# A change to a kernel

A Trainium2 kernel in Tile. Each change is traced through the code before it is run; then its result is given, and at the end why.

## The inputs

From the reference program:

~~~python
D_MODEL = 1024
BATCH = 1
SEQ = 1024
DEPTH = 2
LRU_WIDTH = D_MODEL
LRU_BLOCKS = 8
LRU_BLOCK = LRU_WIDTH // LRU_BLOCKS
CONV_WIDTH = 4
LRU_C = 8.0
HEAD_DIM = 64
N_Q_HEADS = D_MODEL // HEAD_DIM
N_KV_HEADS = 2
GQA_GROUP = N_Q_HEADS // N_KV_HEADS
ATTN_WIDTH = N_Q_HEADS * HEAD_DIM
KV_WIDTH = N_KV_HEADS * HEAD_DIM
WINDOW = 128
REL_BUCKETS = 32
REL_MAX_DIST = 128
CHUNK = 128
GMLP_WIDTH = 2 * D_MODEL
GMLP_GROUPS = 8
GMLP_GROUP_DIM = GMLP_WIDTH // GMLP_GROUPS
EPS = 1e-6
N_EVEN = (DEPTH + 1) // 2
N_ODD = DEPTH // 2
IN_A_SPLITS = (LRU_WIDTH, LRU_WIDTH, ATTN_WIDTH, KV_WIDTH, KV_WIDTH, ATTN_WIDTH)
IN_A_WIDTH = sum(IN_A_SPLITS)
OUT_A_WIDTH = LRU_WIDTH + ATTN_WIDTH
IN_C_WIDTH = 3 * GMLP_WIDTH
kernel_name = "hybrid_rglru_swa_sink_chunked_gmlp"
~~~

The reference program's inputs, by name, type and shape:

~~~text
x: float32 [1, 1024, 1024]
norm_a: float32 [1, 1024]
w_in_a: float32 [1, 1024, 4352]
conv_w: float32 [1, 4, 1024]
conv_b: float32 [1, 1024]
gate_a_w: float32 [1, 8, 128, 128]
gate_a_b: float32 [1, 1024]
gate_x_w: float32 [1, 8, 128, 128]
gate_x_b: float32 [1, 1024]
lru_lambda: float32 [1, 1024]
q_norm_g: float32 [1, 64]
k_norm_g: float32 [1, 64]
sinks: float32 [1, 16]
w_out_a: float32 [1, 2048, 1024]
rel_bias: float32 [32, 16]
norm_c: float32 [1, 1024]
w_in_c: float32 [1, 1024, 6144]
ln_v_g: float32 [1, 2048]
ln_v_b: float32 [1, 2048]
spatial_w: float32 [1, 8, 128, 128]
spatial_b: float32 [1, 8, 128]
w_out_c: float32 [1, 2048, 1024]
~~~

## The kernel

This version passes the check below. Parts that the changes do not touch are left out, as marked.

~~~python
import math
from contextlib import ExitStack
import numpy as np
import concourse.bass as bass
import concourse.tile as tile
from concourse import mybir
from concourse.masks import make_identity
from concourse._compat import with_exitstack
F32 = mybir.dt.float32
F32R = mybir.dt.float32r
AF = mybir.ActivationFunctionType
ALU = mybir.AluOpType
AX = mybir.AxisListType
ET = mybir.EngineType
P = 128
S = 1024
D = 1024
# ... lines 18 to 43 left out
def trunk_kernel(
    ctx, tc, x, norm_a, w_in_a, conv_w, conv_b, gate_a_w, gate_a_b, gate_x_w, gate_x_b,
    lru_lambda, q_norm_g, k_norm_g, sinks, w_out_a, rel_bias, norm_c, w_in_c, ln_v_g,
    ln_v_b, spatial_w, spatial_b, w_out_c, onehot, out,
):
    nc = tc.nc
    ctx.enter_context(tc.manual_schedule(engines={ET.PE}))
    w_in_a, w_out_a, w_in_c, w_out_c = w_in_a[0], w_out_a[0], w_in_c[0], w_out_c[0]
    x, out = x[0], out[0]
    const = ctx.enter_context(tc.tile_pool(name="const", bufs=1))
    big = ctx.enter_context(tc.tile_pool(name="big", bufs=16))
    wpool = ctx.enter_context(tc.tile_pool(name="wpool", bufs=5))
    rawpool = ctx.enter_context(tc.tile_pool(name="rawpool", bufs=2))
    ps = ctx.enter_context(tc.tile_pool(name="ps", bufs=8, space=bass.MemoryType.PSUM))
    dram = ctx.enter_context(tc.tile_pool(name="dram", bufs=1, space=bass.MemoryType.DRAM))
    def bank(name):
        return ps.tile([P, 512], F32, tag="p", name=name)
    def big_tile(dt, name):
        return big.tile([P, 2048], dt, tag="m", name=name)
    specs = []
    index = {}
    def add_spec(key, src):
        index[key] = len(specs)
        specs.append(src)
    def cols_k4(w, kh, c0):
        return w[kh * 512:(kh + 1) * 512, c0:c0 + 256].rearrange("(k p) c -> p k c", p=P)
    def cols_k8(w, c0):
        return w[:, c0:c0 + P].rearrange("(k p) c -> p k c", p=P)
    def cols_k2(w, r0, c0):
        return w[r0:r0 + 256, c0:c0 + 512].rearrange("(k p) c -> p k c", p=P)
    for kh in range(2):
        add_spec(("kv", kh), cols_k4(w_in_a, kh, C_K))
# ... lines 76 to 91 left out
            raws[j] = rawpool.tile([P, specs[j].shape[1], specs[j].shape[2]], F32, tag="raw", name=f"raw{j}")
            nc.sync.dma_start(out=raws[j], in_=specs[j])
    def load_weights(i, prefetch=True):
        for j in range(len(wtiles), min(i, last_spec[0]) + 1):
            fetch_weights(j)
            hi = wpool.tile(list(raws[j].shape), F32R, tag="wh", name=f"wh{j}")
# ... lines 98 to 100 left out
            wtiles.append((hi, lo))
# ... lines 102 to 107 left out
    def mm3(acc, lh, ll, rh, rl, first, last, shared=False):
        nc.tensor.matmul(acc, lhsT=lh, rhs=rh, start=first, stop=False, skip_group_check=shared)
        nc.tensor.matmul(acc, lhsT=lh, rhs=rl, start=False, stop=False, skip_group_check=shared)
        nc.tensor.matmul(acc, lhsT=ll, rhs=rh, start=False, stop=last, skip_group_check=shared)
# ... lines 112 to 119 left out
    def power_rsqrt(dst, mean, width, name):
        m = small.tile([P, width], F32, tag="rsq", name=name)
        nc.vector.tensor_scalar(out=m, in0=mean[0], scalar1=mean[1], scalar2=EPS, op0=ALU.mult, op1=ALU.add)
        nc.gpsimd.tensor_tensor(out=dst, in0=m, in1=half_neg[:, :width], op=ALU.pow)
    small = ctx.enter_context(tc.tile_pool(name="small", bufs=4))
    def norm_rs(xt, t, pool):
        xs = pool.tile([P, D], F32, tag="x4k", name=f"nxs{t}", bufs=3)
        ss = small.tile([P, 1], F32, tag="nss", name=f"nss{t}")
        nc.scalar.activation(out=xs, in_=xt, func=AF.Square, accum_out=ss)
        rs = small.tile([P, 1], F32, tag="nrs", name=f"nrs{t}")
        power_rsqrt(rs, (ss, 1.0 / D), 1, f"nm{t}")
        return xs, rs
    def norm_mul(xt, xs, rs, gain, parts=1):
        n = D // parts
        for i in range(parts):
            sl = slice(i * n, (i + 1) * n)
            nc.vector.scalar_tensor_tensor(out=xs[:, sl], in0=xt[:, sl], scalar=rs, in1=gain[:, sl],
                                           op0=ALU.mult, op1=ALU.mult)
    def h_tiles(tag):
        return [[[big_tile(F32R, f"{tag}{part}{i}{j}").rearrange("p (k s) -> p k s", k=4) for j in range(2)]
# ... lines 140 to 142 left out
    def norm_transpose(xs, name, hh, hl, t):
        for i in range(2):
            pt = bank(f"pt{name}_{i}")
            for k in range(4):
                nc.tensor.transpose(pt[:, k * P:(k + 1) * P], xs[:, (4 * i + k) * P:(4 * i + k + 1) * P], ident)
# ... lines 148 to 154 left out
        wh, wl = weight(*key)
# ... lines 156 to 169 left out
    pre = p0.enter_context(tc.tile_pool(name="pre", bufs=1, reuse_waits="tile"))
    xps = {}
    def load_x(t):
        if t % 2 == 0:
            xps[t // 2] = big_tile(F32, f"xp{t // 2}").rearrange("p (t c) -> p t c", t=2)
# ... lines 175 to 189 left out
    kt = [big_tile(F32R, f"kt{h}").rearrange("p (r s) -> p r s", r=2) for h in range(NKV)]
    v_tiles = [big_tile(F32R, f"vt{i}")[:, :1536].rearrange("p (b h c) -> p b h c", b=4, h=NKV) for i in range(2)]
    def kv_pass(t, w_part, h_part, first, last):
        if first:
            kst[t] = bank(f"pk{t}")
        hs = (hh, hl)[h_part]
        for kh in range(2):
            w = weight("kv", kh)[w_part]
            for k in range(4):
                kk = kh * 4 + k
                nc.tensor.matmul(kst[t][:, :256], lhsT=h_at(hs, kk, t * P, P), rhs=w[:, k, :],
                                 start=first and kk == 0, stop=last and kk == 7)
    def kv_raw(t):
        kraw = pre.tile([P, 256], F32, tag="kraw", name=f"kraw{t}", bufs=2)
# ... lines 204 to 207 left out
        sq = pre.tile([P, P], F32, tag="ksq", name=f"ksq{t}", bufs=2)
        nc.vector.tensor_tensor(out=sq, in0=kraw[:, :P], in1=kraw[:, :P], op=ALU.mult)
        ss = small.tile([P, 2], F32, tag="kss", name=f"kss{t}")
        nc.vector.tensor_reduce(out=ss, in_=sq.rearrange("p (h d) -> p h d", d=HD), axis=AX.X, op=ALU.add)
# ... lines 212 to 215 left out
    def k_norm(t):
        kraw, rs = kst[t]
        kn = pre.tile([P, 2, HD], F32, tag="kn", name=f"kn{t}", bufs=2)
# ... lines 219 to 221 left out
        ks_h = pre.tile([P, 2, 2, HD], F32R, tag="ks_h", name=f"ks_h{t}", bufs=2)
        ks_l = pre.tile([P, 2, 2, HD], F32R, tag="ks_l", name=f"ks_l{t}", bufs=2)
# ... lines 224 to 226 left out
    def k_transpose(t, ks_h, ks_l):
        pt = bank(f"pkt{t}")
        for h in range(2):
            for r, ks in enumerate((ks_h, ks_l)):
# ... lines 231 to 235 left out
    def col(r0, n):
        return cols[:, r0 + n:r0 + n + 1]
# ... lines 238 to 241 left out
    def load_consts():
# ... lines 243 to 245 left out
        for r0, src in ((R_CONV_B, conv_b), (R_GAB, gate_a_b), (R_GXB, gate_x_b), (R_LAM, lru_lambda)):
            nc.sync.dma_start(out=rows[r0:r0 + 8, :], in_=src[0].rearrange("(k p) -> k p", p=P))
# ... lines 248 to 259 left out
    yb = [None] * 4
    def gb_step(c, f, half, khalf):
        if yb[c] is None:
            yb[c] = big_tile(F32, f"yb{c}").rearrange("p (f s) -> p f s", f=2)
        if khalf == 0:
            gb_acc[0] = bank(f"gb{c}_{f}_{half}")
        acc = gb_acc[0]
        proj_stationary_w(acc, ("gb", 2 * c + f), hh, hl, half * 512, khalf * 4, khalf * 4 + 4)
        return (yb[c][:, f, half * 512:(half + 1) * 512], acc) if khalf == 1 else None
    def gb_silu(c):
        nc.scalar.activation(out=yb[c], in_=yb[c], func=AF.Silu)
    def gb_part(c, f, half):
        for kh in range(2):
            evac = gb_step(c, f, half, kh)
        nc.scalar.copy(out=evac[0], in_=evac[1])
    def decay_consts():
        lam = cols[:, R_LAM:R_LAM + 8]
        sp = [const.tile([P, 8], F32, name=f"sp{i}") for i in range(5)]
        tt, stt, tsc = nc.vector.tensor_tensor, nc.vector.scalar_tensor_tensor, nc.vector.tensor_scalar
        tsc(out=sp[0], in0=lam, scalar1=-1.0, scalar2=None, op0=ALU.mult)
        tt(out=sp[1], in0=sp[0], in1=lam, op=ALU.max)
        nc.vector.memset(sp[2], math.exp(-1.0))
        nc.gpsimd.tensor_tensor(out=sp[2], in0=sp[2], in1=sp[1], op=ALU.pow)
        tsc(out=sp[3], in0=sp[2], scalar1=2.0, scalar2=None, op0=ALU.add)
        nc.vector.reciprocal(out=sp[3], in_=sp[3])
        tt(out=sp[2], in0=sp[2], in1=sp[3], op=ALU.mult)
        tt(out=sp[3], in0=sp[2], in1=sp[2], op=ALU.mult)
        tsc(out=sp[4], in0=sp[3], scalar1=1.0 / 17.0, scalar2=None, op0=ALU.mult)
        for i in range(15, 1, -2):
            stt(out=sp[4], in0=sp[4], scalar=1.0 / i, in1=sp[3], op0=ALU.add, op1=ALU.mult)
        stt(out=sp[4], in0=sp[4], scalar=1.0, in1=sp[2], op0=ALU.add, op1=ALU.mult)
        tsc(out=sp[0], in0=sp[0], scalar1=0.0, scalar2=None, op0=ALU.max)
        stt(out=sp[4], in0=sp[4], scalar=2.0, in1=sp[0], op0=ALU.mult, op1=ALU.add)
        tsc(out=c_full, in0=sp[4], scalar1=-8.0, scalar2=None, op0=ALU.mult)
        tsc(out=c_half, in0=sp[4], scalar1=-4.0, scalar2=None, op0=ALU.mult)
# ... lines 295 to 298 left out
    def mul_next(t):
        if t < NT:
            norm_mul(xts[t], *xsr[t], gain_a, parts=2 if t < 2 else 1)
# ... lines 302 to 352 left out
    at = p1.enter_context(tc.tile_pool(name="at", bufs=2, reuse_waits="tile"))
    units = [(c, b) for c in range(4) for b in range(NT)]
    state = [dict() for _ in units]
# ... lines 356 to 365 left out
    def q_step(hc, j):
        c, half = divmod(hc, 2)
        p, kh = divmod(j, 2)
        if kh == 0:
            q_state["acc"] = bank(f"pq{hc}_{p}")
        proj_stationary_w(q_state["acc"], ("q", c, p), hh, hl, half * 512, kh * 4, kh * 4 + 4)
        return kh == 1
    def q_parts(hc, p):
# ... lines 374 to 379 left out
        sq = at.tile([P, 4, P], F32, tag="sq", name=f"sq{hc}_{p}", bufs=1)
# ... lines 381 to 387 left out
    def q_stats(hc, p, sq):
        acc = bank(f"st{hc}_{p}")
        for b in range(4):
            nc.tensor.matmul(acc[:, 2 * b:2 * b + 2], lhsT=sq[:, b, :], rhs=pair_ones, start=True, stop=True)
        m = small.tile([P, 8], F32, tag="qm", name=f"qm{hc}_{p}", bufs=2)
        rs = small.tile([P, 8], F32, tag="qrs", name=f"qrs{hc}_{p}", bufs=5)
        rms = small.tile([P, 8], F32, tag="qrms", name=f"qrms{hc}_{p}", bufs=5)
        nc.vector.tensor_scalar(out=m, in0=acc[:, :8], scalar1=1.0 / HD, scalar2=EPS, op0=ALU.mult, op1=ALU.add)
        nc.gpsimd.tensor_tensor(out=rs, in0=m, in1=half_neg, op=ALU.pow)
        nc.gpsimd.tensor_tensor(out=rms, in0=m, in1=rs, op=ALU.mult)
        q_state[hc][1].append((rs, rms))
# ... lines 399 to 407 left out
    def att_s(u):
        c, b = units[u]
        st = state[u]
        kv = c // 2
        e, k0 = st["e"], st["k0"]
# ... lines 413 to 418 left out
        for hp in range(2):
            acc = bank(f"ps{u}_{hp}")
# ... lines 421 to 426 left out
            for j in range(2):
                h = 2 * hp + j
                nc.vector.tensor_tensor_reduce(
                    out=e[:, h, k0:256], in0=acc[:, j * 256:j * 256 + kw], in1=e[:, h, k0:256],
                    scale=rs[:, 2 * (b % 4) + j:2 * (b % 4) + j + 1],
                    scalar=sink_bc[:, 4 * c + h:4 * c + h + 1], op0=ALU.add, op1=ALU.max,
# ... lines 433 to 436 left out
        nc.vector.tensor_tensor(out=es, in0=sink_bc[:, 4 * c:4 * c + 4], in1=nm, op=ALU.add)
        st["nm"], st["sums"], st["es"] = nm, sums, es
    def att_exp(u):
        st = state[u]
        e = st["e"][:, :, st["k0"]:256]
        for h in range(4):
            nc.scalar.activation(out=e[:, h], in_=e[:, h], func=AF.Exp,
                                 bias=st["nm"][:, h:h + 1], accum_out=st["sums"][:, h:h + 1])
        nc.scalar.activation(out=st["es"], in_=st["es"], func=AF.Exp)
    def att_scale(u):
        st = state[u]
        e = st["e"][:, :, st["k0"]:256]
        den = small.tile([P, 4], F32, tag="den", name=f"den{u}")
        nc.vector.tensor_tensor(out=den, in0=st["sums"], in1=st["es"], op=ALU.add)
# ... lines 451 to 453 left out
    def att_pt(u):
        c, b = units[u]
        st = state[u]
        st["ph"], st["pl"] = [None, None], [None, None]
        for half in range(0 if b else 1, 2):
            pt = bank(f"ppt{u}_{half}")
            for h in range(4):
                nc.tensor.transpose(pt[:, h * P:(h + 1) * P], st["e"][:, h, half * P:(half + 1) * P], ident)
            ph = at.tile([P, 2, 2, P], F32R, tag=f"ph{half}", name=f"ph{u}_{half}", bufs=1)
            pl = at.tile([P, 2, 2, P], F32R, tag=f"pl{half}", name=f"pl{u}_{half}", bufs=1)
# ... lines 464 to 466 left out
            st["ph"][half], st["pl"][half] = ph, pl
    def att_pv(u):
        c, b = units[u]
        st = state[u]
# ... lines 471 to 473 left out
        for par in range(2):
            o = acc[:, par * 256:(par + 1) * 256]
            for n, half in enumerate(halves):
                blk = b - 1 + half
                vt = v_tiles[blk // 4][:, blk % 4, kv, par * HD:par * HD + P]
                ph = st["ph"][half][:, par].rearrange("p j s -> p (j s)")
                pl = st["pl"][half][:, par].rearrange("p j s -> p (j s)")
# ... lines 481 to 485 left out
        st["acc"], st["ot"] = acc, ot
    def att_out(u):
        c, b = units[u]
        acc, ot = state[u]["acc"], state[u]["ot"]
        nc.vector.tensor_tensor(out=ot[0:HD, :], in0=acc[0:HD, 0:256], in1=ot[0:HD, :], op=ALU.add)
        nc.vector.tensor_tensor(out=ot[HD:P, :], in0=acc[HD:P, 256:512], in1=ot[HD:P, :], op=ALU.add)
        y = yb[c][:, :, b * P:(b + 1) * P]
# ... lines 493 to 496 left out
    def mix_a_part(n, kind, half, khalf):
        if khalf == 0:
            mix_acc[n, kind, half] = bank(f"{kind}{n}_{half}")
        proj_stationary_w(mix_acc[n, kind, half], (kind, n), hh, hl, half * 512, khalf * 4, khalf * 4 + 4)
    def mix_a_product(n, kind):
        for half in range(2):
            for kh in range(2):
                mix_a_part(n, kind, half, kh)
    def mix_a_first(b):
        if b == 0:
            za0[0] = big_tile(F32, "za0").rearrange("p (i s) -> p i s", i=2)
        i, half, kh = b // 4, (b // 2) % 2, b % 2
        mix_a_part(0, ("za", "ga")[i], half, kh)
        return (za0[0][:, i, half * 512:(half + 1) * 512], mix_acc[0, ("za", "ga")[i], half]) if kh else None
# ... lines 511 to 521 left out
    for t in range(NU + 2):
        c, b = divmod(t, NT)
# ... lines 524 to 539 left out
            gb_silu(c)
        if new:
            evac = gb_step(c + 1, b // 4, (b // 2) % 2, b % 2) if c < 3 else mix_a_first(b)
        else:
            for kh in range(2):
                mix_a_part(1, "ga", t - NU, kh)
        if 1 <= t <= NU:
            att_scale(t - 1)
        if new and b in SPLIT_STEPS:
            load_weights(SPLIT_STEPS[b] + 4 * c)
        if q_done:
            q_stats(hc, j // 2, q_parts(hc, j // 2))
        if evac:
            nc.scalar.copy(out=evac[0], in_=evac[1])
        if t >= 2:
            att_pv(t - 2)
        if new:
            att_s(t)
        if t >= 2:
            att_out(t - 2)
    manual.__exit__(None, None, None)
    p1.close()
    def load_x1(src, tiles):
        for i in range(len(tiles), len(tiles) + 2):
            xt = big_tile(F32, "x1").rearrange("p (t c) -> p t c", t=2)
            nc.sync.dma_start(out=xt, in_=src[i * 256:(i + 1) * 256, :].rearrange("(t p) c -> p t c", p=P))
            tiles.append(xt)
    def split_a(hi, lo, src):
        hi, lo = [part.rearrange("p (k s) -> p k s", k=2) for part in (hi, lo)]
        nc.scalar.copy(out=hi, in_=src)
        nc.vector.tensor_tensor(out=lo, in0=src, in1=hi.bitcast(F32), op=ALU.subtract)
        return hi, lo
    def split_b(src, name):
        hi = wpool.tile([P, 2, 512], F32R, tag="wh", name=f"wh_{name}")
        lo = wpool.tile([P, 2, 512], F32R, tag="wl", name=f"wl_{name}")
        nc.scalar.copy(out=hi, in_=src)
        nc.vector.tensor_tensor(out=lo, in0=src, in1=hi.bitcast(F32), op=ALU.subtract)
        return hi, lo
    def load_quarter(alloc, w, r0, nh):
        ts = []
        for j in range(2):
            ts.append(alloc(j))
            nc.sync.dma_start(out=ts[j], in_=cols_k2(w, r0 + 256 * j, nh * 512))
        return ts
    def raw_quarter(w, r0, nh, name):
        return load_quarter(lambda j: rawpool.tile([P, 2, 512], F32, tag="raw", name=f"{name}{j}"), w, r0, nh)
    def winograd(acc_tiles, pool_of, w, parts, b11, b21, first_a, done, after):
# ... lines 587 to 649 stand in the diff
                    pa.append(first_a)
                else:
                    parts_tile = big_tile(F32R, f"wa{s}_{j}")
                    pa.append(split_a(parts_tile[:, :1024], parts_tile[:, 1024:], src_a[j]))
                pb.append(split_b(src_b[j], f"w{s}_{j}"))
            return pa, pb
# ... lines 656 to 671 stand in the diff
                [(j, m) for j in range(2) for m in range(4)]
            for j, m in order:
# ... lines 674 to 686 stand in the diff
    ahead[0] = 4
    ya = [None] * 4
    p3 = ExitStack()
    ma = p3.enter_context(tc.tile_pool(name="ma", bufs=1, reuse_waits="tile"))
    def mix_a_conv(n):
        if n == 0:
            z = za0[0][:, 0, :]
        else:
            z = ma.tile([P, S], F32, tag="z", name=f"z{n}")
            for h in range(2):
                nc.scalar.copy(out=z[:, h * 512:(h + 1) * 512], in_=mix_acc[n, "za", h])
        xa = ma.tile([P, S], F32, tag="xa", name=f"xa{n}", bufs=2)
        nc.scalar.activation(out=xa, in_=z, func=AF.Identity, scale=col(R_CONV_W + 24, n), bias=col(R_CONV_B, n))
        for d in range(1, 4):
            nc.vector.scalar_tensor_tensor(out=xa[:, d:], in0=z[:, :S - d], scalar=col(R_CONV_W + 8 * (3 - d), n),
                                           in1=xa[:, d:], op0=ALU.mult, op1=ALU.add)
        return xa
    def mix_a_split(n, xa):
        xh = ma.tile([P, S], F32R, tag="xh", name=f"xh{n}")
        xl = ma.tile([P, S], F32R, tag="xl", name=f"xl{n}")
        nc.scalar.copy(out=xh, in_=xa)
        nc.vector.tensor_tensor(out=xl, in0=xa, in1=xh.bitcast(F32), op=ALU.subtract)
        return xa, xh, xl
    def mix_a_silu(n):
        sg = ma.tile([P, S], F32, tag="sg", name=f"sg{n}")
        if n % 2 == 0:
            ya[n // 2] = big_tile(F32, f"ya{n // 2}").rearrange("p (f s) -> p f s", f=2)
        y = ya[n // 2][:, n % 2, :]
        for h in range(2):
            sl = slice(h * 512, (h + 1) * 512)
            ga = mix_acc[n, "ga", h] if n else za0[0][:, 1, sl]
            nc.scalar.activation(out=sg[:, sl], in_=ga, func=AF.Sigmoid)
            nc.vector.tensor_tensor(out=y[:, sl], in0=ga, in1=sg[:, sl], op=ALU.mult)
        return y
    def mix_a_gates(n, xa, xh, xl):
        gr = ma.tile([P, 2, P], F32, tag="gr", name=f"gr{n}")
        nc.sync.dma_start(out=gr[:, 0, :], in_=gate_a_w[0, n])
        nc.sync.dma_start(out=gr[:, 1, :], in_=gate_x_w[0, n])
        gh = ma.tile([P, 2, P], F32R, tag="gh", name=f"gh{n}")
        gl = ma.tile([P, 2, P], F32R, tag="gl", name=f"gl{n}")
        nc.scalar.copy(out=gh, in_=gr)
        nc.vector.tensor_tensor(out=gl, in0=gr, in1=gh.bitcast(F32), op=ALU.subtract)
        r = ma.tile([P, S], F32, tag="r", name=f"r{n}", bufs=2)
        it = ma.tile([P, S], F32, tag="it", name=f"it{n}")
        for j, (dst, brow) in enumerate(((r, R_GAB), (it, R_GXB))):
            for h in range(2):
                sl = slice(h * 512, (h + 1) * 512)
                acc = bank(f"gt{n}_{j}_{h}")
                mm3(acc, gh[:, j, :], gl[:, j, :], xh[:, sl], xl[:, sl], True, True)
                nc.scalar.activation(out=dst[:, sl], in_=acc, func=AF.Sigmoid, bias=col(brow, n))
        return r, it, xa
    def mix_a_scan(n, r, it, xa):
# ... lines 739 to 741 left out
        nc.vector.scalar_tensor_tensor(out=em, in0=r, scalar=1.0, in1=em, op0=ALU.add, op1=ALU.mult)
        nc.gpsimd.tensor_tensor(out=it, in0=it, in1=xa, op=ALU.mult)
        nc.vector.scalar_tensor_tensor(out=r, in0=em, scalar=2.0, in1=em, op0=ALU.add, op1=ALU.mult)
        nc.scalar.activation(out=r, in_=r, func=AF.Sqrt, scale=-1.0)
        nc.vector.tensor_scalar(out=em, in0=em, scalar1=1.0, scalar2=None, op0=ALU.add)
        nc.vector.tensor_tensor(out=it, in0=it, in1=r, op=ALU.mult)
        nc.vector.tensor_tensor_scan(out=r, data0=em, data1=it, initial=0.0, op0=ALU.mult, op1=ALU.add)
# ... lines 749 to 756 left out
    ys = [mix_a_silu(0)]
    conv = mix_a_conv(1)
    manual.__exit__(None, None, None)
    ys.append(mix_a_silu(1))
    gates = mix_a_gates(0, *split)
    split = mix_a_split(1, conv)
    mix_a_out(ys[0], mix_a_scan(0, *gates))
# ... lines 764 to 767 left out
    mix_a_out(ys[1], mix_a_scan(1, *gates))
# ... lines 769 to 783 left out
    b11 = raw_quarter(w_out_a, 1024, 0, "rawa")
    first = split_a(ma.tile([P, S], F32R, tag="xh", name="first_a0"), ma.tile([P, S], F32R, tag="xl", name="first_a1"),
                    yb[0][:, :, 0:512])
    mix_a_product(7, "ga")
    mix_a_out(mix_a_silu(7), r)
    p3.close()
    p4 = ExitStack()
    late = {"po": p4.enter_context(tc.tile_pool(name="po", bufs=1, reuse_waits="tile"))}
    h1h, h1l = [[None] * 2 for _ in range(2)], [[None] * 2 for _ in range(2)]
    st_all = const.tile([P, NT, 8, 6], F32, name="st_all")
    def v_stats(t, g, src):
        for i in range(2):
            nc.vector.bn_stats(out=st_all[:, t, g + i, :], in_=src[:, i * 256:(i + 1) * 256])
    def v_tile(t):
        acc = bank(f"v0_{t}")
        for k in range(8):
            wh, wl = weight("v", k // 2)
            mm3(acc, h_at(h1h, k, t * P, P), h_at(h1l, k, t * P, P), wh[:, k % 2, :], wl[:, k % 2, :],
                k == 0, k == 7)
        vst = late["vp"].tile([P, 1024], F32, tag="vst", name=f"vst{t}", bufs=4)[:, :512]
        nc.scalar.copy(out=vst, in_=acc)
        v_stats(t, 0, acc)
        nc.sync.dma_start(out=vdram[0:2, :, t, :].rearrange("g p c -> p g c"),
                          in_=vst.rearrange("p (g c) -> p g c", g=2))
    def x1_row(t):
        return x1[t // 2][:, t % 2, :]
    def norm_c_transpose(t):
        for hs, part in ((h1h, "h"), (h1l, "l")):
            for i in range(2):
                if hs[i][t // 4] is None:
                    hs[i][t // 4] = big_tile(F32R, f"g{part}{i}{t // 4}").rearrange("p (k s) -> p k s", k=4)
        norm_transpose(x1_row(t), f"c{t}", h1h, h1l, t)
    def x1_done(t, nh, dst):
        if nh == 1 - t // 4:
            xt = x1_row(t)
            nc.sync.dma_start(out=x1dram[t * P:(t + 1) * P, :], in_=xt)
            _, rs = norm_rs(xt, f"c{t}", late["po"])
            norm_mul(xt, xt, rs, late["gain_c"])
    def out_a_after(s, j, m):
        if s == 0 and j == 0 and m == 0:
            load_x1(x, x1)
        if s == 7 and (j, m) == (0, 0):
            late["gain_c"] = late["po"].tile([P, D], F32, tag="gain_c", name="gain_c")
            nc.sync.dma_start(out=late["gain_c"], in_=rows_bc(norm_c[0], D))
        if s == 12 and j == 1 and m in (1, 3):
            norm_c_transpose(m // 2)
        if s == 13 and j == 1 and m in (0, 1):
            norm_c_transpose(2 + m)
    b21_tile = big_tile(F32, "b21").rearrange("p (j k s) -> p j k s", j=2, k=2)
# ... lines 833 to 839 stand in the diff
    late["vp"] = p5.enter_context(tc.tile_pool(name="vp", bufs=1, reuse_waits="tile"))
    for t in range(4):
        v_tile(t)
        norm_c_transpose(4 + t)
    (b11, b12), (b21, b22) = [[(h1h[i][j], h1l[i][j]) for j in range(2)] for i in range(2)]
    tsum = [[big_tile(F32R, f"t{i}{part}").rearrange("p (k s) -> p k s", k=4) for part in "hl"] for i in range(4)]
    whole = {}
    def token_sum(i):
        if i == 0:
            tiles = [late["vp"].tile([P, 2, 512], F32, tag=f"vsum{j}", name=f"t0w{j}") for j in range(2)]
            whole[0] = [tiles[k // 2][:, k % 2, :] for k in range(4)]
        elif i == 1:
            whole[1] = [late["vp"].tile([P, 512], F32, tag="sum", name=f"t1w{k}", bufs=4) for k in range(4)]
        p, q = ((b12, b11), (b22, 0), (b22, b12), (b21, 1))[i]
        for k in range(4):
            eng = nc.vector if k % 2 == 0 else nc.gpsimd
            dst = whole[i % 2][k]
            ph, pl = [part[:, k, :].bitcast(F32) for part in p]
            if i % 2 == 0:
                qh, ql = [part[:, k, :].bitcast(F32) for part in q]
                eng.tensor_tensor(out=dst, in0=ph, in1=qh, op=ALU.subtract)
                eng.tensor_tensor(out=dst, in0=dst, in1=pl, op=ALU.add)
                eng.tensor_tensor(out=dst, in0=dst, in1=ql, op=ALU.subtract)
            else:
                eng.tensor_tensor(out=dst, in0=pl, in1=whole[q][k], op=ALU.subtract)
                eng.tensor_tensor(out=dst, in0=dst, in1=ph, op=ALU.add)
    def token_sum_split(i):
        for k in range(4):
            hi, lo = [part[:, k, :] for part in tsum[i]]
            nc.scalar.copy(out=hi, in_=whole[i % 2][k])
            nc.vector.tensor_tensor(out=lo, in0=whole[i % 2][k], in1=hi.bitcast(F32), op=ALU.subtract)
    def v_operands(vc):
        raw = []
        for d in range(2):
            for kh in range(2):
                pool, tag = (late["vp"], f"raw{kh}") if d else (rawpool, "raw")
                raw.append(pool.tile([P, 4, 256], F32, tag=tag, name=f"rawv{vc}_{d}{kh}"))
                nc.sync.dma_start(out=raw[-1], in_=cols_k4(w_in_c, kh, GW + vc * 512 + d * 256))
        a11, a12, a21, a22 = raw
        sums, ops = [], []
        def make(i):
            if i == 2:
                sums.extend(late["vp"].tile([P, 4, 256], F32, tag=f"vsum{j}", name=f"vs{vc}_{j}") for j in range(2))
                nc.gpsimd.tensor_tensor(out=sums[0], in0=a21, in1=a22, op=ALU.add)
                nc.gpsimd.tensor_tensor(out=sums[1], in0=sums[0], in1=a11, op=ALU.subtract)
            elif i == 4:
                nc.gpsimd.tensor_tensor(out=a11, in0=a11, in1=a21, op=ALU.subtract)
            elif i == 5:
                nc.gpsimd.tensor_tensor(out=a12, in0=a12, in1=sums[1], op=ALU.subtract)
            src = [a11, a12, *sums[::-1], a11, a12, a22][i] if i > 1 else raw[i]
            hi = wpool.tile([P, 4, 256], F32R, tag="wh", name=f"whv{vc}_{i}")
            lo = wpool.tile([P, 4, 256], F32R, tag="wl", name=f"wlv{vc}_{i}")
            nc.scalar.copy(out=hi, in_=src)
            nc.vector.tensor_tensor(out=lo, in0=src, in1=hi.bitcast(F32), op=ALU.subtract)
            ops.append((hi, lo))
# ... lines 895 to 904 left out
    bops = {"b11": b11, "b21": b21, "b22": b22, "t1": tsum[0], "t2": tsum[1], "t3": tsum[2], "t4": tsum[3]}
    plan = [(0, False, "b11"), (1, False, "b21"), (0, True, "t2"), (2, False, "t1"), (0, True, "t3"), (2, True, "b22"),
            (0, True, "t4")]
    def run(steps):
        for f, *args in steps:
            f(*args)
    def v_chunk(vc, ops, steps):
        sets = [[bank(f"v{vc}_{j}_{i}") for i in range(2)] for j in range(3)]
        vs = [late["vp"].tile([P, 1024], F32, tag="vst", name=f"vst{vc}_{j}", bufs=4) for j in range(4)]
        for i, (j, adds, bop) in enumerate(plan):
            (ah, al), (bh, bl) = ops[i], bops[bop]
            for m in range(4):
                acc = sets[j][m // 2][:, (m % 2) * 256:(m % 2 + 1) * 256]
                for k in range(4):
                    tok = slice(m * P, (m + 1) * P)
                    mm3(acc, bh[:, k, tok], bl[:, k, tok], ah[:, k, :], al[:, k, :], not adds and k == 0 and m % 2 == 0, k == 3,
                        shared=True)
            first = i in (0, 2, 3)
            q = {0: 0, 1: 0, 2: 1, 3: 3, 4: 3, 5: 1, 6: 2}[i]
            for h in range(2):
                dst = vs[q][:, h * 512:(h + 1) * 512]
                if first or i == 6:
                    nc.scalar.copy(out=dst, in_=sets[j][h])
                else:
                    nc.vector.tensor_tensor(out=dst, in0=sets[j][h], in1=dst, op=ALU.add)
            if not first:
                d, th = divmod(q, 2)
# ... lines 932 to 935 left out
            run(steps.get(i, []))
    def group_operands(kind, g):
        c0 = (2 * GW if kind == "g" else 0) + g * 256
        raw = []
        for kh in range(2):
            raw.append(rawpool.tile([P, 4, 256], F32, tag="raw", name=f"raw{kind}{g}_{kh}"))
            nc.sync.dma_start(out=raw[kh], in_=w_in_c[kh * 512:(kh + 1) * 512, c0:c0 + 256].rearrange("(k p) c -> p k c", p=P))
        (a11, a12), (a21, a22) = [[raw[kh][:, :, d * P:(d + 1) * P] for kh in range(2)] for d in range(2)]
        sums = []
        ops = []
        def add_up(i):
            sums.append(late["vp"].tile([P, 4, P], F32, tag="sum", name=f"s{i}{kind}{g}", bufs=4))
            p, q, op = ((a21, a22, ALU.add), (sums[0], a11, ALU.subtract), (a11, a21, ALU.subtract),
                        (a12, sums[1 % len(sums)], ALU.subtract))[i]
            nc.gpsimd.tensor_tensor(out=sums[i], in0=p, in1=q, op=op)
        def split(i):
            srcs = (a11, a12) if i == 0 else (a22,) if i == 3 else (sums[1], sums[0]) if i == 1 else sums[2:]
            hi = wpool.tile([P, 2, 4, P], F32R, tag="wh", name=f"wh{kind}{g}_{i}")
            lo = wpool.tile([P, 2, 4, P], F32R, tag="wl", name=f"wl{kind}{g}_{i}")
            for j, src in enumerate(srcs):
                nc.scalar.copy(out=hi[:, j], in_=src)
                nc.vector.tensor_tensor(out=lo[:, j], in0=src, in1=hi[:, j].bitcast(F32), op=ALU.subtract)
                ops.append((hi[:, j], lo[:, j]))
# ... lines 959 to 967 left out
    for vc in range(1, 4):
        steps = {0: [(make, 5)], 1: [(make, 6)]}
        v_chunk_steps = {}
        def load_next():
            if vc < 3:
                v_chunk_steps["next"] = v_operands(vc + 1)
            else:
                following.extend(group_operands(*order[0]))
                for i, part in {0: 2, 1: 2, 2: 3, 3: 3, 5: 5, 6: 6}.items():
                    steps.setdefault(part, []).extend(following[1].get(i, []))
# ... lines 978 to 980 left out
        steps[1].append((load_next,))
# ... lines 982 to 984 left out
        if vc == 1:
            steps[2].append((token_sum, 3))
            steps[3].append((token_sum_split, 3))
# ... lines 988 to 994 left out
    gp = late["vp"] = p5.enter_context(tc.tile_pool(name="gp", bufs=1, reuse_waits="tile"))
# ... lines 996 to 1000 left out
    def group_prep(g):
        v = big_tile(F32, f"vg{g}").rearrange("p (t c) -> p t c", t=NT)
# ... lines 1003 to 1005 left out
        sb = gp.tile([P, P], F32, tag="sb", name=f"sb{g}", bufs=2)
# ... lines 1007 to 1022 left out
    def group_norm(t, v, lng, lnb, vh, vl):
# ... lines 1024 to 1026 left out
        nc.vector.scalar_tensor_tensor(out=vv, in0=vv, scalar=rstd[:, t:t + 1], in1=lnb,
                                       op0=ALU.mult, op1=ALU.add)
        nc.scalar.copy(out=vh[:, t, :], in_=vv)
        nc.gpsimd.tensor_tensor(out=vl[:, t, :], in0=vv, in1=vh[:, t, :].bitcast(F32), op=ALU.subtract)
    def group_product(kind, g, ops, done, steps):
        accs = [bank(f"{kind}{g}_{i}") for i in range(3)]
        for i, (j, adds, bop) in enumerate(plan):
            acc = accs[j]
            (ah, al), (bh, bl) = ops[i], bops[bop]
            for k in range(4):
                mm3(acc, ah[:, k, :], al[:, k, :], bh[:, k, :], bl[:, k, :], not adds and k == 0, k == 3, shared=True)
            done(i, acc)
            run(steps.get(i, []))
    def group_gate(g, ops, steps):
        sg = big_tile(F32, f"sg{g}").rearrange("p (d h s) -> p d h s", d=2, h=2)
        c11, c12, c21, c22 = [sg[:, d, h, :] for d in range(2) for h in range(2)]
        def done(i, acc):
            if i in (0, 2, 3):
                nc.scalar.copy(out={0: c11, 2: c12, 3: c22}[i], in_=acc)
            elif i == 6:
                nc.scalar.activation(out=c21, in_=acc, func=AF.Silu)
            else:
                c = {1: c11, 4: c22, 5: c12}[i]
                nc.vector.tensor_tensor(out=c, in0=acc, in1=c, op=ALU.add)
                nc.scalar.activation(out=c, in_=c, func=AF.Silu)
        group_product("g", g, ops, done, steps)
        return sg
    def group_u(g, ops, sg, steps):
        us = [gp.tile([P, 512], F32, tag="ug", name=f"ug{g}_{i}", bufs=4) for i in range(4)]
        c11, c12, c21, c22 = us
        gates = [sg[:, d, h, :] for d in range(2) for h in range(2)]
        def done(i, acc):
            if i in (0, 2, 3):
                nc.scalar.copy(out={0: c11, 2: c12, 3: c22}[i], in_=acc)
            elif i == 6:
                nc.vector.tensor_tensor(out=c21, in0=acc, in1=gates[2], op=ALU.mult)
            else:
                j = {1: 0, 4: 3, 5: 1}[i]
                nc.vector.tensor_tensor(out=us[j], in0=acc, in1=us[j], op=ALU.add)
                nc.gpsimd.tensor_tensor(out=us[j], in0=us[j], in1=gates[j], op=ALU.mult)
        group_product("u", g, ops, done, steps)
        return us
    def group_spatial(g, d, half, ug, vhl, w2, sb):
        vh, vl = vhl
        y = gp.tile([P, 4, P], F32, tag="yt", name=f"yt{g}_{d}_{half}", bufs=2)
        avs, yys = [], []
        for i in range(2):
            acc = bank(f"s{g}_{d}_{half}_{i}")
            for j in range(2):
                ch = half * 4 + i * 2 + j
                o = acc[:, j * 256:(j + 1) * 256]
                nc.tensor.matmul(o, lhsT=vh[:, ch, d * P:(d + 1) * P], rhs=w2, start=True, stop=False)
                nc.tensor.matmul(o, lhsT=vl[:, ch, d * P:(d + 1) * P], rhs=w2, start=False, stop=True)
            avs.append(acc.rearrange("p (c r t) -> p r c t", c=2, r=2))
            yys.append(y[:, 2 * i:2 * i + 2, :])
        for av, yy in zip(avs, yys):
            nc.vector.tensor_tensor(out=yy, in0=av[:, 0], in1=bc(sb, 1, 2), op=ALU.add)
        for av, yy in zip(avs, yys):
# ... lines 1085 to 1093 stand in the diff
        nxt, steps = following
        if kind == "g":
            v, lng, lnb, sb, ws = group_prep(g)
            w2 = []
            for i, args in enumerate(spatial):
                steps.setdefault(i, []).insert(i > 0, (group_spatial, *args))
            steps.setdefault(4, []).append((group_mask, ws))
            steps[5].append((lambda: w2.append(group_ws(g, ws)),))
            sg = group_gate(g, ops, steps)
        else:
            vh = gp.tile([P, NT, 256], F32R, tag="vh", name=f"vh{g}")
            vl = gp.tile([P, NT, 256], F32R, tag="vl", name=f"vl{g}")
            for i in range(8):
                steps.setdefault(i // 2 if g == 7 else min(i, 6), []).append((group_norm, i, v, lng, lnb, vh, vl))
            us = group_u(g, ops, sg, steps)
            spatial = [(g, d, half, us[2 * d + half], (vh, vl), w2[0], sb)
                       for d, half in ((0, 0), (0, 1), (1, 1), (1, 0))]
        ops = nxt
        following = group_operands(*order[n + 2]) if n + 2 < len(order) else (None, {})
    load_y(0)
    for args in spatial:
        group_spatial(*args)
    manual.__exit__(None, None, None)
    b11 = raw_quarter(w_out_c, 0, 0, "rawc")
    load_y(1)
    first_tile = big_tile(F32R, "first_c")
# ... lines 1120 to 1127 stand in the diff
    sp = ctx.enter_context(tc.tile_pool(name="sp", bufs=1, reuse_waits="tile"))
# ... lines 1129 to 1141 stand in the diff
    for i in range(NDIST + 1):
        dist = 255 - i
        if 0 <= dist < window:
            if dist < max_exact:
                b = dist
            else:
                b = min(max_exact + int(math.log(dist / max_exact) / math.log(max_dist / max_exact)
                                        * (buckets - max_exact)), buckets - 1)
        else:
            b = buckets
        oh[b, i] = 1.0
    return oh
_INS = ['x', 'norm_a', 'w_in_a', 'conv_w', 'conv_b', 'gate_a_w', 'gate_a_b', 'gate_x_w', 'gate_x_b',
        'lru_lambda', 'q_norm_g', 'k_norm_g', 'sinks', 'w_out_a', 'rel_bias', 'norm_c', 'w_in_c', 'ln_v_g',
        'ln_v_b', 'spatial_w', 'spatial_b', 'w_out_c']
_OUTS = [((1, 1024, 1024), 'float32')]
def kernel(**inputs):
    import numpy as _np
    import concourse.bacc as _bacc
    import concourse.tile as _tile
    from concourse import mybir as _mybir
    from concourse.bass_utils import run_bass_kernel_spmd as _run
    nc = _bacc.Bacc("TRN2", target_bir_lowering=False, num_devices=1, dynamic_dma_scratch_size=1024)
    arrays, args = {}, []
    given = {name: _np.ascontiguousarray(inputs[name]) for name in _INS}
    given["onehot"] = distance_onehot()
    for name, a in given.items():
        arrays[f"in_{name}_dram"] = a
        args.append(nc.dram_tensor(f"in_{name}_dram", a.shape, _mybir.dt.from_np(a.dtype), kind="ExternalInput").ap())
    for i, (shape, dtype) in enumerate(_OUTS):
        dt = _mybir.dt.from_np(_np.dtype(dtype))
        args.append(nc.dram_tensor(f"out_{i}_dram", shape, dt, kind="ExternalOutput").ap())
    with _tile.TileContext(nc, schedule_with_timeline_sim=True) as tc:
        trunk_kernel(tc, *args)
    r = _run(nc, [arrays], core_ids=[0])
    got = tuple(r.results[0][f"out_{i}_dram"] for i in range(len(_OUTS)))
    return got[0]
~~~

## The check

Each version is built for the chip and then run in the instruction-level simulator with its race detector on. The run must end, and the outputs must be finite and agree with the reference within bounds. A version can fail by a data race, a semaphore race, a deadlock, NaN or inf, wrong values, a read of memory that it has not written, or a refusal by the build. The simulator fills memory that was never written with NaN and refuses most reads of bytes that still belong to an earlier tile. Tile gives a tile its slot at its first write; tiles of one tag take their slots in the order in which the code first writes them, while other ready work may be reordered; a deadlock over slots is found when the kernel is built. The race detector takes semaphore waits and drains, with what follows from them, as order. Queue order serves between TensorE's matmuls and transposes, except in the row-tile case below; on another engine it does not order a compute instruction's write after an earlier compute instruction's read, whatever the distance. It also counts as data races, when nothing orders them, two engines on one PSUM bank and 32-partition quadrant, reads included; two matmuls from different row tiles of one tiling mode into one bank and quadrant; and two Pool instructions in which different Q7 cores both read or both write the same 16 partitions, the cores being counted from each operand's start partition. A wait on an engine's compute instruction covers its earlier compute instructions. Most reads of SBUF or PSUM bytes last written under another tensor's name are refused, padding included.

## Change 1, to the kernel above

~~~diff
--- before.py
+++ after.py
@@ -587,63 +587,58 @@
         sub, add = ALU.subtract, ALU.add
         plan = [(0, False, (0, 0)), (1, False, (0, 0)), (1, False, (1, 1)), (0, True, (0, 1)), (1, True, (0, 1)),
                 (0, True, (1, 1)), (0, True, (1, 0))]
-        bs = [{"b11": b11, "b21": b21}] + [{} for _ in parts[1:]]
-        xs = [None] * len(parts)
-        def load_b(n, name):
-            if n == len(parts) or name in bs[n]:
-                return
-            kh, nh = int(name[1]) - 1, int(name[2]) - 1
-            r0 = parts[n][0] + kh * 512
-            if n and name == "b12":
-                bs[n][name] = raw_quarter(w, r0, nh, f"{name}_{n}_")
-            else:
-                bs[n][name] = load_quarter(lambda j: pool_of().tile([P, 2, 512], F32, tag="braw",
-                                                                    name=f"{name}_{n}_{j}", bufs=6), w, r0, nh)
+        turns = [(i, n) for i in range(3) for n in range(2)] + [(i, n) for n in range(2) for i in (3, 4)] + \
+            [(i, n) for i in (5, 6) for n in range(2)]
+        needs = [["b11"], ["b21"], ["b12"], ["b22"], [], ["b12", "b22"], ["b21"]]
+        t = [b11, None]
+        b = {(0, "b11"): b11, (0, "b21"): b21}
+        xs = {}
+        loaded = [0]
+        def load_b(s):
+            while loaded[0] <= min(s, len(turns) - 1):
+                i, n = turns[loaded[0]]
+                for name in needs[i]:
+                    if i < 2 and n == 0:
+                        continue
+                    kh, nh = int(name[1]) - 1, int(name[2]) - 1
+                    tag, bufs = ("t1", 2) if i == 0 else ("braw", 4)
+                    b[n, name] = load_quarter(
+                        lambda j: pool_of().tile([P, 2, 512], F32, tag=tag, name=f"{name}_{i}{n}_{j}", bufs=bufs),
+                        w, parts[n][0] + kh * 512, nh)
+                loaded[0] += 1
         def combine(eng, dst, p, q, op):
             for j in range(2):
                 eng.tensor_tensor(out=dst[j], in0=p[j], in1=q[j], op=op)
-        def sources(n, i):
-            ys = parts[n][1]
-            (a11, a12), (a21, a22) = [[[ys[2 * kh + j][:, :, i * 512:(i + 1) * 512] for j in range(2)]
-                                       for kh in range(2)] for i in range(2)]
-            t = bs[n]["b11"]
-            eb = nc.gpsimd if i == 5 else nc.vector
+        def sources(i, n):
+            (a11, a21), (a12, a22) = [[[parts[n][1](2 * kh + j)[:, :, h * 512:(h + 1) * 512] for j in range(2)]
+                                       if i > 1 or kh == i else None for h in range(2)] for kh in range(2)]
+            pool, vector = nc.gpsimd, nc.vector
             if i == 0:
-                return a11, t
+                t[n] = b[n, "b11"]
+                return a11, t[n]
             if i == 1:
-                load_b(n, "b21")
-                return a12, bs[n]["b21"]
+                return a12, b[n, "b21"]
             if i == 2:
-                if n == 0:
-                    st = big_tile(F32, "sa0").rearrange("p (j k s) -> p j k s", j=2, k=2)
-                    xs[n] = [st[:, j] for j in range(2)]
-                else:
-                    xs[n] = [pool_of().tile([P, 2, 512], F32, tag="x4k", name=f"sa{n}_{j}", bufs=3)
-                             for j in range(2)]
-                load_b(n, "b12")
-                load_b(n, "b22")
-                combine(nc.gpsimd, xs[n], a21, a22, add)
-                combine(eb, t, bs[n]["b12"], t, sub)
-                return xs[n], t
+                xs[n] = [pool_of().tile([P, 2, 512], F32, tag="x4k", name=f"sa{n}_{j}", bufs=3) for j in range(2)]
+                combine(pool, xs[n], a21, a22, add)
+                combine(vector, t[n], b[n, "b12"], t[n], sub)
+                return xs[n], t[n]
             if i == 3:
-                combine(nc.gpsimd, xs[n], xs[n], a11, sub)
-                combine(eb, t, bs[n]["b22"], t, sub)
-                return xs[n], t
+                combine(pool, a21, a11, a21, sub)
+                combine(pool, a11, xs[n], a11, sub)
+                combine(vector, t[n], b[n, "b22"], t[n], sub)
+                return a11, t[n]
             if i == 4:
-                combine(nc.gpsimd, xs[n], a12, xs[n], sub)
-                return xs[n], bs[n]["b22"]
+                combine(pool, a12, a12, a11, sub)
+                return a12, b[n, "b22"]
             if i == 5:
-                combine(nc.gpsimd, a21, a11, a21, sub)
-                combine(eb, bs[n]["b12"], bs[n]["b22"], bs[n]["b12"], sub)
-                load_b(n + 1, "b11")
-                return a21, bs[n]["b12"]
-            load_b(n, "b21")
-            combine(eb, t, bs[n]["b21"], t, sub)
-            load_b(n + 1, "b21")
-            return a22, t
+                combine(vector, b[n, "b12"], b[n, "b22"], b[n, "b12"], sub)
+                return a21, b[n, "b12"]
+            combine(vector, t[n], b[n, "b21"], t[n], sub)
+            return a22, t[n]
         def operands(s):
-            n, i = divmod(s, 7)
-            src_a, src_b = sources(n, i)
+            load_b(s + 1)
+            src_a, src_b = sources(*turns[s])
             pa, pb = [], []
             for j in range(2):
                 if s == 0 and j == 0:
@@ -656,16 +651,13 @@
         sets = {}
         manual = tc.manual_schedule(engines={ET.Pool, ET.SP})
         manual.__enter__()
-        load_b(0, "b12")
-        load_b(0, "b22")
         ops = operands(0)
-        count = 7 * len(parts)
-        for s in range(count):
-            n, i = divmod(s, 7)
+        count = len(turns)
+        for s, (i, n) in enumerate(turns):
             nxt = operands(s + 1) if s + 1 < count else None
             pa, pb = ops
             bank_set, adds, (ih, nh) = plan[i]
-            if not adds:
+            if not adds and n == 0:
                 sets[bank_set] = [bank(f"m{s}_{m}") for m in range(4)]
             accs = sets[bank_set]
             order = [(j, m) for m in range(4) for j in range(2)] if s == count - 1 else \
@@ -674,13 +666,13 @@
                 for k in range(2):
                     sl = slice(m * P, (m + 1) * P)
                     mm3(accs[m], pa[j][0][:, k, sl], pa[j][1][:, k, sl], pb[j][0][:, k, :], pb[j][1][:, k, :],
-                        not adds and j == 0 and k == 0, j == 1 and k == 1, shared=True)
-                if j == 1:
-                    t = 4 * ih + m
-                    dst = acc_tiles[t // 2][:, t % 2, nh * 512:(nh + 1) * 512]
+                        not adds and n == 0 and j == 0 and k == 0, n == 1 and j == 1 and k == 1, shared=True)
+                if j == 1 and n == 1:
+                    tok = 4 * ih + m
+                    dst = acc_tiles[tok // 2][:, tok % 2, nh * 512:(nh + 1) * 512]
                     nc.vector.tensor_tensor(out=dst, in0=accs[m], in1=dst, op=add)
-                    if n == len(parts) - 1 and i in (1, 4, 5, 6):
-                        done(t, nh, dst)
+                    if i in (1, 4, 5, 6):
+                        done(tok, nh, dst)
                 after(s, j, m)
             ops = nxt
         manual.__exit__(None, None, None)
@@ -833,7 +825,8 @@
     b21 = load_quarter(lambda j: b21_tile[:, j], w_out_a, 1536, 0)
     x1 = []
     load_x1(x, x1)
-    winograd(x1, lambda: late["po"], w_out_a, [(1024, yb), (0, ya)], b11, b21, first, x1_done, out_a_after)
+    winograd(x1, lambda: late["po"], w_out_a, [(1024, yb.__getitem__), (0, ya.__getitem__)], b11, b21, first, x1_done,
+             out_a_after)
     last_spec[0] = len(specs) - 1
     p4.close()
     p5 = ExitStack()
@@ -1085,9 +1078,9 @@
             nc.vector.tensor_tensor(out=yy, in0=av[:, 1], in1=yy, op=ALU.add)
         nc.gpsimd.tensor_tensor(out=ug, in0=y.rearrange("p c t -> p (c t)"), in1=ug, op=ALU.mult)
         nc.sync.dma_start(out=ydram[g, :, d, half * 512:(half + 1) * 512], in_=ug)
-    yg = []
+    yg = {}
     def load_y(g):
-        yg.append(big_tile(F32, f"yg{g}").rearrange("p (f s) -> p f s", f=2))
+        yg[g] = big_tile(F32, f"yg{g}").rearrange("p (f s) -> p f s", f=2)
         nc.sync.dma_start(out=yg[g], in_=ydram[g])
     spatial = []
     for n, (kind, g) in enumerate(order):
@@ -1120,8 +1113,8 @@
     first = split_a(first_tile[:, :1024], first_tile[:, 1024:], yg[0][:, :, 0:512])
     b21_tile = big_tile(F32, "b21c").rearrange("p (j k s) -> p j k s", j=2, k=2)
     b21 = load_quarter(lambda j: b21_tile[:, j], w_out_c, 512, 0)
-    load_y(2)
-    load_y(3)
+    for g in (4, 5, 2, 3):
+        load_y(g)
     x2 = []
     load_x1(x1dram, x2)
     p5.close()
@@ -1129,13 +1122,11 @@
     def store(t, n, dst):
         nc.sync.dma_start(out=out[t * P:(t + 1) * P, n * 512:(n + 1) * 512], in_=dst)
     def out_c_after(s, j, m):
-        if s == 0 and j == 0 and m == 0:
+        if s < 2 and j == 0 and m == 0:
+            load_y(6 + s)
+        if s == 2 and j == 0 and m == 0:
             load_x1(x1dram, x2)
-        if s == 1 and j == 0:
-            load_y(4 + m)
-            yg_late.append(yg[4 + m])
-    yg_late = []
-    winograd(x2, lambda: sp, w_out_c, [(0, yg[0:4]), (1024, yg_late)], b11, b21, first, store, out_c_after)
+    winograd(x2, lambda: sp, w_out_c, [(0, yg.__getitem__), (1024, lambda g: yg[4 + g])], b11, b21, first, store, out_c_after)
 def distance_onehot():
     max_exact, buckets, max_dist, window = 16, 32, 128, 128
     oh = np.zeros((33, NDIST + 1), np.float32)
~~~

### Trace

1. The diff, in order.
- `winograd` set-up: seven products for part 0 then part 1 become 14 interleaved `turns`. `load_b` walks `needs`. Tags `t1` (2 bufs) and `braw` (4, was 6). `sources(i, n)` combines in place in the activation tiles. `xs[n]` is always two `x4k` tiles with `bufs=3`; part 0 previously used a `big` tile, `sa0`.
- Main loop: banks taken only at `n == 0`; start only at n=0, stop and evacuation only at n=1.
- Call for out_a: `yb.__getitem__`, `ya.__getitem__`.
- `yg` becomes a dict; tiles 4, 5, 2, 3 load before the call, and 6 and 7 in `out_c_after`.

2. Turn order by hand. s=0..5 are (0,0),(0,1),(1,0),(1,1),(2,0),(2,1); s=6..9 are (3,0),(4,0),(3,1),(4,1); s=10..13 are (5,0),(5,1),(6,0),(6,1). `nxt = operands(s + 1)` emits the sources of turn s+1 before the matmuls of turn s.

3. Is the algebra kept with both parts summed in PSUM? Set 0 gets products 0 (s=0,1), 3 (s=6,8), 5 (s=10,11) and 6 (s=12,13). It is added to the quadrant at s=1, 8, 11 and 13, each time after both parts. Set 1 gets product 1 (s=2,3), then new banks for product 2 (s=4,5) and product 4 (s=7,9). Each evacuation sees the sum over n of what the old code added in two pieces. Start is raised once per bank, at n=0, j=0, k=0. In `sources`, a11 becomes a11 − old a21 through the sequence a21 = a11 − a21, then a11 = xs − a11, giving a21+a22−a11, the old value at product 3. a12 − a11 matches product 4, and a21 matches product 5. The values are right.

4. PSUM capacity: sets 0 and 1 hold 8 banks. At s=4 the new set 1 needs the banks evacuated at s=3, which DVE reads without needing s=4. At s=12 the transposes of each call of `norm_c_transpose` need two banks; set 1 was last evacuated at s=9, so four are free.

5. Completion of rows. For tok 0..3, `x1_done` acts with nh=1, which is product 4 at s=9; the nh=0 half was finished at s=3. `gain_c` is set at s=7, before s=9. For tok 4..7 it acts at s=13 with nh=0, after the nh=1 half at s=11. Transposes of tokens 0..3 at s=12 and 13 follow s=9.

6. The late loads of `yg`. `load_y(6)` and `load_y(7)` are emitted in s=0 and s=1. Their first readers are the a12 list of turn (1,1), emitted by `operands(3)` inside s=2. For i=0 and i=1 the comprehension touches only kh==i, so no missing key is looked up; tiles 4 and 5 serve turn (0,1). The names exist and are written first.

7. `braw` with four slots, two per quarter. Order: b21 of part 1, b12_0, b12_1, b22_0, b22_1, then b12/b22 of part 0, of part 1, then b21 twice. b12_1 (emitted in `operands(4)`) needs b21's slots, freed by the split in `operands(3)`. b22_0 needs b12_0, read in `operands(4)`. The tight case is `operands(9)`: `load_b(10)` emits b12 and b22 before `sources(4, 1)`, whose split reads b22_1. The blocked party is the SP queue, while the freeing readers are ACT and DVE, which do not need that DMA. It drains.

8. `x4k` is next: does three suffice for the live `sa` tiles? The allocation is `xs[n] = [pool_of().tile([P, 2, 512], F32, tag="x4k", name=f"sa{n}_{j}", bufs=3) for j in range(2)]`, and the first writer is `combine(pool, xs[n], a21, a22, add)` on Pool. `operands(4)` for (2,0) writes sa0_0 into slot 0 and sa0_1 into slot 1. `operands(5)` for (2,1) writes sa1_0 into slot 2 and then sa1_1, for which no slot is left. It must have the slot of sa0_0 or sa0_1.

9. When is sa0_0 released? Its readers are the split for turn 4, and `combine(pool, a11, xs[n], a11, sub)` for (3,0), emitted by `operands(6)`. That last read is on Pool, and it stands after the write of sa1_1 in the program. The same holds for sa0_1. So sa1_1's write waits for a Pool instruction that follows it.

10. Could Pool run the later combine first? The loop is enclosed by `manual = tc.manual_schedule(engines={ET.Pool, ET.SP})` and `manual.__enter__()`, so Pool instructions keep the order in which they are written there. No other engine reads sa0 in a way that would end its life early, since the reader in (3,0) is `nc.gpsimd` through `pool`. The old code had no such demand: sa0 sat in a `big` tile and part 1 began only after part 0, so at most two `sa` tiles shared `x4k` with `norm_rs`. The Trainium skill's remark that the GpSimd queue is strict FIFO points the same way on the chip.

11. Could `norm_rs` enlarge the tag? It also gives `bufs=3`, so the count is three either way. In out_c the pool is `sp`, again with three slots, so the same circle appears in the second call.

12. Remaining places. `t1` holds only b11 of part 1, two tiles in two slots. The `po` footprint named here is 12 + 8 + 16 + 4 KiB, against 12 + 24 + 4 KiB before, so space does not grow. Rewriting a11 in place after its split is a tracked write after read. The Pool operands all lie in SBUF.

13. Weighing: values, banks and loads hold. The finding met first is the four live `sa` tiles in three slots with writer and freeing reader on one ordered Pool stream. It does not depend on timing, and the slot cycle should be met while the kernel is built. The forecast is a deadlock; the residual doubt is whether manual order on Pool is enforced as written.

Verdict before the run: it deadlocks (chance of passing: 10 in 100).

### Result

The version deadlocked.

~~~text
DeadlockException: Deadlock detected!
Tile raw34_6677 (needed by I-6678, InstDMACopy from kernel.py::93) is waiting for a slot of tag 'raw' of pool 'rawpool' (bufs=2); all of that tag's slots are held by rawa0_5466, rawa1_5468.
Tile sa1_1_5850 (needed by I-5852, InstTensorTensor from kernel.py::611) is waiting for a slot of tag 'x4k' of pool 'po' (bufs=3); all of that tag's slots are held by sa0_0_5773, sa0_1_5774, sa1_0_5849.
Tile wh_w8_0_6070 (needed by I-6072, InstTensorCopy from kernel.py::575) is waiting for a slot of tag 'wh' of pool 'wpool' (bufs=5); all of that tag's slots are held by wh_w5_1_5865, wh_w6_0_5930, wh_w6_1_5937, wh_w7_0_6002, wh_w7_1_6009.
Tile b22_50_0_6135 (needed by I-6136, InstDMACopy from kernel.py::582) is waiting for a slot of tag 'braw' of pool 'po' (bufs=4); all of that tag's slots are held by b12_50_0_6131, b12_50_1_6133, b22_31_0_5993, b22_31_1_5995.
If the tiles on a line above must be live at the same time, raise bufs= for their tag or give some of them another tag.
  line 1165, in kernel: with _tile.TileContext(nc, schedule_with_timeline_sim=True) as tc:
~~~

## Trying a fix

Steps 8 to 10 found it: `sa1_1` waits on `x4k`, bufs=3, held by `sa0_0`, `sa0_1`, `sa1_0`. A repair can end that four-tile demand. Summing into `a21` needs no scratch in either call, whereas a fourth buffer grows `po` and `sp`.

~~~diff
--- before.py
+++ after.py
@@ -593,5 +593,4 @@
         t = [b11, None]
         b = {(0, "b11"): b11, (0, "b21"): b21}
-        xs = {}
         loaded = [0]
         def load_b(s):
@@ -620,11 +619,9 @@
                 return a12, b[n, "b21"]
             if i == 2:
-                xs[n] = [pool_of().tile([P, 2, 512], F32, tag="x4k", name=f"sa{n}_{j}", bufs=3) for j in range(2)]
-                combine(pool, xs[n], a21, a22, add)
+                combine(pool, a21, a21, a22, add)
                 combine(vector, t[n], b[n, "b12"], t[n], sub)
-                return xs[n], t[n]
+                return a21, t[n]
             if i == 3:
-                combine(pool, a21, a11, a21, sub)
-                combine(pool, a11, xs[n], a11, sub)
+                combine(pool, a11, a21, a11, sub)
                 combine(vector, t[n], b[n, "b22"], t[n], sub)
                 return a11, t[n]
@@ -633,4 +630,5 @@
                 return a12, b[n, "b22"]
             if i == 5:
+                combine(pool, a21, a22, a11, sub)
                 combine(vector, b[n, "b12"], b[n, "b22"], b[n, "b12"], sub)
                 return a21, b[n, "b12"]
~~~

Turn 2 leaves a21+a22 in `a21`, turn 3 leaves a21+a22−a11 in `a11`, and turn 5 restores a11−a21 as `a22` minus the new `a11`. No `sa` tile remains, so Pool cannot wait on its own later read. The rounding of product 5 changes slightly. The `braw` wait should drain through ACT and DVE; a hidden slot fault in `big` or left-out lines is the remaining risk. Chance of passing: 82 in 100.

The patched version passed the check.

The run bears out that `x4k` was the blocking tag: with the `sa` tiles gone and `braw` still at four slots, the build finishes and the outputs stay within bounds. The patch cures the fault and keeps the interleaving; it gives up the separate sum tile, so `a21` is rewritten twice and product 5 is rounded differently. Both calls share the mended lines. The patched version was not run on a chip.

## Why change 1 failed

The deciding rule comes from the code and the message: on an engine kept in written order, a write that needs a slot must not stand before the read, on that engine, which frees the slot. `tc.manual_schedule(engines={ET.Pool, ET.SP})` keeps Pool in that order.

Before the change, part 0's sums lay in the `big` tile `sa0`, and part 1 ran only after part 0.

On a chip. The build stops while the instructions are being ordered, so no program exists and nothing reaches a chip.

The trace in hindsight. Steps 8 to 10 decided it. False in step 3: "a11 becomes a11 − old a21" names the wrong tile, since it is a21 that takes a11 − a21 while a11 takes xs − a11; the values that the products read are still right. Step 7's "It drains" is borne out by the patched version, which leaves the `braw` loads and their four slots as they were; the `braw` line of the message was a stream stalled behind the `x4k` cycle. Step 7 is wrong to call `operands(9)` the one tight case: `operands(10)` and `operands(11)` also emit `braw` loads before the reads that free their slots, and these drain in the same way. The doubt in step 13 about manual order on Pool is settled by the message.

To carry over. When a loop over parts is interleaved, count the tiles of each tag live at once against `bufs`, and on a manually ordered engine check that no write needs a slot which only a later instruction of that engine, or work that waits for one, will free. A freeing read on another engine may be written later if it does not wait for that write, as with the `braw` loads.
